# A change to a kernel

A Trainium2 kernel in Tile. Each change is traced through the code before it is run; then its result is given, and at the end why.

## The inputs

From the reference program:

~~~python
D_MODEL = 2048
BATCH = 1
SEQ = 256
DEPTH = 2
DEC_BATCH = 8
DEC_SEQ = 1
PAST_LEN = 2048
PAGE_SIZE = 128
N_MIXERS = 2
EXPAND = 2
D_INNER = EXPAND * D_MODEL
CONV_WIDTH = 3
GROUP_SIZE = 16
N_GROUPS = D_INNER // GROUP_SIZE
STATE_DIM = 64
SCAN_CHUNK = 128
N_CONV_LAYERS = (DEPTH + 1) // N_MIXERS
N_SSM_LAYERS = DEPTH // N_MIXERS
EPS = 1e-6
kernel_name = "hybrid_shortconv_s5_decode_step"
~~~

The reference program's inputs, by name, type and shape:

~~~text
x_prompt: float32 [1, 256, 2048]
x_sample: float32 [8, 1, 2048]
state_conv: float32 [1, 8, 2, 4096]
state_ssm_re: float32 [1, 8, 256, 64]
state_ssm_im: float32 [1, 8, 256, 64]
conv_norm: float32 [1, 2048]
conv_w_in: float32 [1, 2048, 16384]
conv_w: float32 [1, 3, 4096]
conv_w_out: float32 [1, 4096, 2048]
ssm_norm: float32 [1, 2048]
ssm_w_in: float32 [1, 2048, 8192]
ssm_a_re: float32 [1, 256, 64]
ssm_a_im: float32 [1, 256, 64]
ssm_log_dt: float32 [1, 256]
ssm_b_re: float32 [1, 256, 64, 16]
ssm_b_im: float32 [1, 256, 64, 16]
ssm_c_re: float32 [1, 256, 16, 64]
ssm_c_im: float32 [1, 256, 16, 64]
ssm_d: float32 [1, 4096]
ssm_w_glu: float32 [1, 4096, 4096]
ssm_b_glu: float32 [1, 4096]
ssm_w_out: float32 [1, 4096, 2048]
final_norm: float32 [2048]
~~~

## The kernel

This version passes the check below. Parts that the changes do not touch are left out, as marked.

~~~python
import math
from contextlib import ExitStack
import concourse.bass as bass
import concourse.tile as tile
from concourse import mybir
from concourse.masks import make_identity
from concourse._compat import with_exitstack
F32 = mybir.dt.float32
F32R = mybir.dt.float32r
I32 = mybir.dt.int32
AF = mybir.ActivationFunctionType
ALU = mybir.AluOpType
PSUM = bass.MemoryType.PSUM
DRAM = bass.MemoryType.DRAM
D = 2048
DI = 4096
KD = D // 128
KI = DI // 128
NS = 8
LC = 4
NCH = 64
NP = LC * NCH
T = NP + NS
CB = NCH + NS
G = 256
SD = 64
GS = 16
EPS = 1e-6
GB = 64
SWAP = list(range(16, 32)) + list(range(16))
class Lag:
    def __init__(self, us):
        self.us = us
class Stream:
    def __init__(self):
        self.slots, self.now, self.t = [], 0, 0.0
        self.procs, self.sides, self.hooks = [], [], {}
        self.credit = 0.0
        self.fills, self.extra = [], 0.0
        self.between = []
    def spawn(self, gen, wait):
        self.procs.append([self.now + wait, 0.0, gen])
    def side(self, gen):
        self.sides.append([self.now, gen])
    def at(self, slot, fn, *args):
        self.hooks.setdefault(slot, []).append((fn, args))
    def run_procs(self):
        again = True
        while again:
            again = False
            for p in list(self.procs):
                while p in self.procs and p[0] <= self.now and p[1] <= self.t:
                    try:
                        y = next(p[2])
# ... lines 55 to 58 left out
                    except StopIteration:
                        self.procs.remove(p)
                        again = True
    def fill(self, fn):
        self.fills.append(fn)
    def pop_fill(self):
        if self.fills:
            self.fills.pop(0)()
    def run_sides(self, us):
        us += self.extra
        self.credit = min(self.credit + us, us)
        for p in list(self.sides):
            while p in self.sides and p[0] <= self.now and self.credit > 0:
                try:
                    y = next(p[1])
# ... lines 74 to 79 left out
    def go(self, load, conv_h, conv_l, matmuls, ready, first, budget):
        n, u, fresh = len(self.slots), 0, True
        while u < n or self.procs or self.sides:
            if u < n and fresh:
                load(u + 6)
# ... lines 85 to 93 left out
            self.run_sides(budget(u) if go else 3.0)
            while self.fills:
                self.pop_fill()
            self.now += 1
# ... lines 98 to 108 left out
):
    nc = tc.nc
    PE, V, A, P = nc.tensor, nc.vector, nc.scalar, nc.gpsimd
    mult, add, sub = ALU.mult, ALU.add, ALU.subtract
    wq, mq = nc.sync, nc.sync
    const = ctx.enter_context(tc.tile_pool(name="const", bufs=1))
    dram = ctx.enter_context(tc.tile_pool(name="dram", bufs=1, space=DRAM))
    psm = ctx.enter_context(tc.tile_pool(name="psm", bufs=4, space=PSUM))
    pss = ctx.enter_context(tc.tile_pool(name="pss", bufs=2, space=PSUM))
    ident = const.tile([128, 128], F32, name="ident")
    make_identity(nc, ident)
    ones = const.tile([128, 128], F32, name="ones")
    P.memset(ones, 1.0)
    vecs = const.tile([128, 80], F32, name="vecs")
    g_conv, g_ssm, g_fin, bglu = vecs[:, 0:16], vecs[:, 16:32], vecs[:, 32:48], vecs[:, 48:80]
    Rn = const.tile([128, T], F32, name="Rn")
    acc = const.tile([128, T], F32, name="acc")
    lam4 = const.tile([128, 2, G], F32, name="lam4")
    gmask = const.tile([128, 2], F32, name="gmask")
    lam1 = const.tile([128, 2, G], F32, name="lam1")
    x_d = dram.tile([KD, 128, T], F32, name="x_d")
    x1_d = dram.tile([KD, 128, T], F32, name="x1_d")
    z_d = dram.tile([KI, 128, T], F32, name="z_d")
    u_d = dram.tile([KI, 128, T], F32, name="u_d")
    y_d = dram.tile([KI, 128, T], F32, name="y_d")
    vt_d = dram.tile([KI, 128, 4, 128], F32, name="vt_d")
    yt_d = dram.tile([KI, 128, 8, LC, GS], F32, name="yt_d")
    tt_d = dram.tile([KI, 128, 4, 64], F32, name="tt_d")
    bp_d = dram.tile([128, G, GS], F32, name="bp_d")
    cp_d = dram.tile([128, G, GS], F32, name="cp_d")
    h0_d = dram.tile([128, NS, G], F32, name="h0_d")
    wraw = ctx.enter_context(tc.tile_pool(name="wraw", bufs=3))
    wsp = ctx.enter_context(tc.tile_pool(name="wsp", bufs=4))
    s0p = ctx.enter_context(tc.tile_pool(name="s0p", bufs=1))
    s0 = s0p.tile([128, KI, T], F32R, name="s0")
# ... lines 144 to 146 left out
    def load_raw(i, parts=1, between=lambda: None):
        if i < len(run.slots) and run.slots[i]["m"] == 0:
            s = run.slots[i]
            raw = wraw.tile([128, 8, 256], F32, name="raw")
            w, kq, c0 = s["w"], s["kq"], s["c0"]
            src = w[kq * 1024:(kq + 1) * 1024, c0:c0 + 256].rearrange("(k p) n -> p k n", p=128)
            for m in range(parts):
                cols = slice(m * 256 // parts, (m + 1) * 256 // parts)
                wq.dma_start(raw[:, :, cols], src[:, :, cols])
                if m == 0:
                    between()
            raws[i] = raws[i + 1] = raw
    def conv_h(i):
        if i < len(run.slots):
            m = run.slots[i]["m"]
            whs[i] = wsp.tile([128, 8, 128], F32R, name="wh")
            A.activation(whs[i], raws[i][:, :, m * 128:(m + 1) * 128], AF.Copy)
    def conv_l(i):
        if i < len(run.slots):
            m = run.slots[i]["m"]
            wls[i] = wsp.tile([128, 8, 128], F32R, name="wl", bufs=3)
            parts = 2 if n_ssm <= i < n_glu else 1
            for p in range(parts):
                k = slice(p * 8 // parts, (p + 1) * 8 // parts)
                run.fill(lambda k=k: V.tensor_tensor(wls[i][:, k], raws[i][:, k, m * 128:(m + 1) * 128], whs[i][:, k], op=sub))
            if parts == 1:
                run.pop_fill()
    live = [0]
    def evacuate(gen, main):
        yield from gen
        live[0] -= main
    def ready(s):
        return (s["kq"] > 0 or live[0] < 4 or "ps" in s["group"]) and s.get("ready", lambda: True)()
    def matmuls(i):
        s = run.slots[i]
        g = s["group"]
        kq, nkq, m, H, L = s["kq"], s["nkq"], s["m"], s["H"], s["L"]
        if kq == 0:
            live[0] += "ps" not in g
            g["acc"][m] = (psm if "ps" not in g else pss).tile([128, 512], F32, name=g.get("ps", "acc_ps"))
        ps = g["acc"][m][:, :T]
        wh, wl = whs.pop(i), wls.pop(i)
        for k in range(8):
            kt = kq * 8 + k
            first, last = kt == 0, kt == nkq * 8 - 1
            PE.matmul(ps, wh[:, k, :], H(kt), start=first, stop=False)
            PE.matmul(ps, wh[:, k, :], L(kt), start=False, stop=False)
            if i > 1:
                PE.matmul(ps, wl[:, k, :], H(kt), start=False, stop=last)
            if run.between and k % 2 == 0:
                run.between.pop(0)()
        if i <= 1:
            for k in range(8):
                PE.matmul(ps, wl[:, k, :], H(k), start=False, stop=False)
                if run.between and k % 2 == 0:
                    run.between.pop(0)()
            while i == 1 and run.between:
                run.between.pop(0)()
        if kq == nkq - 1:
            spawn(evacuate(g["done"](2 * g["pair"] + m, ps), "ps" not in g), 1)
    def group(w, c0, pair, nkq, H, L, done, kqs=None, g=None, ready=None):
        g = g or dict(acc={}, done=done, pair=pair)
        for kq in (range(nkq) if kqs is None else kqs):
            for m in range(2):
                s = dict(w=w, kq=kq, c0=c0, m=m, nkq=nkq, H=H, L=L, group=g)
                if ready is not None:
                    s["ready"] = lambda kq=kq: ready(kq)
                run.slots.append(s)
        return g
    def split(x_ap, H, L, scale=None):
        if scale is None:
            A.activation(H, x_ap, AF.Copy)
            V.tensor_tensor(L, x_ap, H, op=sub)
        else:
            A.activation(H, x_ap, AF.Copy, scale=scale)
            V.scalar_tensor_tensor(L, x_ap, scale, H, op0=mult, op1=sub)
    def rstd_from(pool, ssum, out, names):
        p, n = out.shape
        v, r, t = (pool.tile([p, n], F32, name=i) for i in names)
        V.tensor_scalar(v, ssum, 1.0 / D, EPS, op0=mult, op1=add)
        A.activation(t, v, AF.Sqrt)
        V.reciprocal(r, t)
        V.tensor_tensor(t, r, r, op=mult)
        V.tensor_tensor(t, t, v, op=mult)
        V.tensor_scalar(t, t, -0.5, 1.5, op0=mult, op1=add)
        V.tensor_tensor(out, r, t, op=mult)
    def rstd_bcast(pool):
        ps = pss.tile([128, 512], F32, name="ps_a")
        PE.matmul(ps[:, :T], ones, acc, start=True, stop=True)
        rstd_from(pool, ps[:, :T], Rn, ("t1", "cv", "zr"))
    def square_into(pool, x_ap, first):
        if first:
            A.activation(acc, x_ap, AF.Square)
        else:
            sq = pool.tile([128, T], F32, name="zr")
            A.activation(sq, x_ap, AF.Square)
            V.tensor_tensor(acc, acc, sq, op=add)
    xgH, xgL = (lambda kt: s0[:, kt, :]), (lambda kt: s0[:, KD + kt, :])
    conv_ctx = ExitStack()
    enter = lambda name, bufs: conv_ctx.enter_context(tc.tile_pool(name=name, bufs=bufs))
    cc = enter("convc", 1)
    cw = cc.tile([128, 96], F32, name="cw")
    R2 = cc.tile([128, T], F32, name="R2")
    ncp = cc.tile([128, 2, KI], F32, name="ncp")
    nus = cc.tile([128, NS, KI], F32, name="nus")
    cs = cc.tile([128, KI, NS], F32, name="cs")
    wk = enter("convwk", 2)
    st_p = tc.tile_pool(name="start", bufs=1)
    sp = st_p.__enter__()
    xin = [sp.tile([128, D], F32, name=f"xin{i}") for i in range(2)]
    xsm = sp.tile([NS, D], F32, name="xsm")
    xT = sp.tile([128, KD, T], F32, name="xT")
    vr = sp.tile([16, 128], F32, name="vr")
    vr2 = sp.tile([64, 128], F32, name="vr2")
    cr = sp.tile([96, 128], F32, name="cr")
    scn = sp.tile([128, 4, 128], F32, name="scn")
    ss0 = sp.tile([128, 3], F32, name="ss0")
    P.memset(ss0, 1.0)
    vec_rows = lambda g: (g.rearrange("o d -> (o d)") if len(g.shape) == 2 else g).rearrange("(k p) -> k p", p=128)
    def load_x(a, b):
        cols = slice(a * 128, b * 128)
        for h in range(2):
            wq.dma_start(xin[h][:, cols], x_prompt[0, h * 128:(h + 1) * 128, cols])
    copies = []
    def x_tile(kt):
        ps = pss.tile([128, 512], F32, name="ps_a" if kt % 2 else "ps_b")
        ks = slice(kt * 128, (kt + 1) * 128)
        for h in range(2):
            out = ps[:, :NP].rearrange("p (s c) -> p c s", s=LC)[:, h * 32:(h + 1) * 32, :]
            PE.transpose(out, xin[h][:, ks], ident)
        PE.transpose(ps[:, 256:T], xsm[:, ks], ident[:NS, :NS])
        A.activation(xgH(kt), ps[:, :T], AF.Copy, scale=g_conv[:, kt:kt + 1])
        if copies:
            A.activation(*copies.pop(), AF.Copy)
        V.scalar_tensor_tensor(xgL(kt), ps[:, :T], g_conv[:, kt:kt + 1], xgH(kt), op0=mult, op1=sub)
        if kt % 2:
            copies.append((xT[:, kt, :], ps[:, :T]))
        else:
            V.tensor_copy(xT[:, kt, :], ps[:, :T])
    epoch = [0]
    def start_rest():
        A.activation(*copies.pop(), AF.Copy)
        wq.dma_start(vr2[0:16], vec_rows(ssm_norm))
        wq.dma_start(vr2[16:32], vec_rows(final_norm))
        wq.dma_start(vr2[32:64], b_glu.rearrange("o (k p) -> (o k) p", p=128))
        wq.dma_start(cr, conv_w.rearrange("o r (k p) -> (o r k) p", p=128))
        for jh in range(8):
            mq.dma_start(scn[jh * 16:jh * 16 + 16].rearrange("p j n -> p (j n)"),
                         state_conv.rearrange("o b r d -> (o b r) d")[:, jh * 512:(jh + 1) * 512])
        for h in range(2):
            junk = sp.tile([128, D], F32, name="junk")
            A.activation(junk, xin[h], AF.Square, accum_out=ss0[:, h:h + 1])
            yield 1
        junk = sp.tile([128, D], F32, name="junk")
        A.activation(junk[:NS], xsm, AF.Square, accum_out=ss0[:NS, 2:3])
        yield 1
        r3 = sp.tile([128, 3], F32, name="r3")
        rstd_from(sp, ss0, r3, ("n0", "n1", "n2"))
        dg = sp.tile([128, 2, 128], F32, name="dg")
        dgs = sp.tile([NS, NS], F32, name="dgs")
        for h in range(2):
            V.tensor_scalar(dg[:, h], ident, r3[:, h:h + 1], None, op0=mult)
        V.tensor_scalar(dgs, ident[:NS, :NS], r3[:NS, 2:3], None, op0=mult)
        yield 1
        ps = pss.tile([128, 512], F32, name="ps_a")
        for h in range(2):
            out = ps[:, :NP].rearrange("p (s c) -> p c s", s=LC)[:, h * 32:(h + 1) * 32, :]
            PE.matmul(out, ones, dg[:, h], start=True, stop=True)
        PE.matmul(ps[:, 256:T], ones[:NS, :], dgs, start=True, stop=True)
        ps2 = pss.tile([128, 512], F32, name="ps_b")
        PE.transpose(ps2[:, :96], cr, ident[:96, :96])
        PE.transpose(ps2[:, 96:160], vr2, ident[:64, :64])
        A.activation(Rn, ps[:, :T], AF.Copy)
        V.tensor_tensor(R2, Rn, Rn, op=mult)
        V.tensor_copy(cw, ps2[:, :96])
        V.tensor_copy(vecs[:, 16:80], ps2[:, 96:160])
        epoch[0] = 1
        yield 1
        mq.dma_start(ncv_sample[0, :, 0, :], state_conv[0, :, 1, :])
        for kt in range(KD):
            mq.dma_start(x_d[kt], xT[:, kt, :])
        ps = pss.tile([128, 512], F32, name="ps_b")
        for jl in range(4):
            PE.transpose(ps[:, jl * 128:(jl + 1) * 128], scn[:, jl, :], ident)
        yield 1
        sv = ps.rearrange("p (jl jh b r) -> p jh jl b r", jl=4, jh=8, r=2)
        by_tile = lambda t: t.rearrange("p (jh jl) -> p jh jl", jl=4)[:, :, :, None].to_broadcast([128, 8, 4, NS])
        cst = sp.tile([128, KI, NS], F32, name="cst")
        split_j = lambda t: t.rearrange("p (jh jl) b -> p jh jl b", jl=4)
        V.tensor_tensor(split_j(cs), sv[:, :, :, :, 0], by_tile(cw[:, 0:32]), op=mult)
        V.tensor_tensor(split_j(cst), sv[:, :, :, :, 1], by_tile(cw[:, 32:64]), op=mult)
        V.tensor_tensor(cs, cs, cst, op=add)
        st_p.__exit__(None, None, None)
        second_stage()
    yHL = [None, None]
    tabs = {}
    def second_stage():
        hla = enter("hla", 1)
        yHL[0] = [hla.tile([128, 16, T], F32R, name=f"ya{i}") for i in range(2)]
        tb = enter("tab", 1)
        tabs["lam"] = tb.tile([128, 2, 4, G], F32, name="lamT")
        tabs["F"] = tb.tile([128, 2, 4, G], F32, name="Ft")
        tabs["dcol"] = tb.tile([128, 128], F32, name="dcol")
        tabs["msk"] = tb.tile([128, LC], F32, name="msk")
        tabs["eye"] = tb.tile([128, LC, GS], F32, name="eye")
        pre_p = tc.tile_pool(name="pre", bufs=1)
        pr = pre_p.__enter__()
        left = [2]
        def finish(gen):
            yield from gen
            left[0] -= 1
            if left[0] == 0:
                pre_p.__exit__(None, None, None)
                hlb = enter("hlb", 1)
                yHL[1] = [hlb.tile([128, 16, T], F32R, name=f"yb{i}") for i in range(2)]
                side(table_chunks(enter("chunk", 1)))
        side(finish(tables(pr)))
        side(finish(state_layout(pr)))
    def tables(pr):
        lamT, Ft, dcol, msk, eye = (tabs[k] for k in ("lam", "F", "dcol", "msk", "eye"))
        nt = lambda name: pr.tile([128, 2, SD], F32, name=name)
        ar, ai = nt("ar"), nt("ai")
        mq.dma_start(ar, a_re[0].rearrange("(a g) p -> g a p", a=2))
        mq.dma_start(ai, a_im[0].rearrange("(a g) p -> g a p", a=2))
        ld = pr.tile([128, 2], F32, name="ld")
        ldr = pr.tile([2, 128], F32, name="ldr")
        mq.dma_start(ldr, log_dt.rearrange("o (a g) -> (o a) g", a=2))
        dr = pr.tile([128, 2, GS], F32, name="dr")
        mq.dma_start(dr, d_skip.rearrange("o (j gl h) -> (o j) gl h", gl=2, h=GS))
        ev = ident.rearrange("p (a s h) -> p a s h", a=2, h=GS)
        P.tensor_copy(eye, ev[:, 0])
        yield 2
        V.tensor_tensor(eye, eye, ev[:, 1], op=add)
        V.tensor_reduce(msk, eye, axis=mybir.AxisListType.X, op=add)
        gm = pr.tile([128, 2, LC], F32, name="gm")
        V.tensor_reduce(gm, ident.rearrange("p (s g h) -> p g s h", s=LC, g=2), axis=mybir.AxisListType.X, op=add)
        V.tensor_reduce(gmask, gm, axis=mybir.AxisListType.X, op=add)
        drr = pr.tile([128, 2, LC, GS], F32, name="drr")
        P.tensor_copy(drr, dr[:, :, None, :].to_broadcast([128, 2, LC, GS]))
        ps = pss.tile([128, 512], F32, name="ps_a")
        PE.transpose(ps[:, :2], ldr, ident[:2, :2])
        yield 1
        V.tensor_copy(ld, ps[:, :2])
        ps = pss.tile([128, 512], F32, name="ps_a")
        PE.transpose(ps[:, :128], drr.rearrange("j a s h -> j (a s h)"), ident)
        yield 1
        V.tensor_copy(dcol, ps[:, :128])
        M = 12582912.0
        def exp_(out, x, shape, tag):
            k, r, q = (pr.tile(shape, F32, name=f"e{tag}{i}") for i in range(3))
            ki = pr.tile(shape, I32, name=f"e{tag}i")
            c1 = C_T if shape[-1] > 2 else C_S
            V.tensor_scalar(k, x, 1.4426950408889634, M, op0=mult, op1=add)
            V.tensor_scalar(k, k, M, None, op0=sub)
            V.tensor_scalar(k, k, -126.0, 127.0, op0=ALU.max, op1=ALU.min)
            yield 3 * c1
            V.scalar_tensor_tensor(r, k, -0.693359375, x, op0=mult, op1=add)
            V.scalar_tensor_tensor(r, k, 2.12194440e-4, r, op0=mult, op1=add)
            V.tensor_scalar(q, r, 1.0 / 5040, None, op0=mult)
            yield 3 * c1
            for c in (1.0 / 720, 1.0 / 120, 1.0 / 24, 1.0 / 6, 0.5, 1.0):
                V.scalar_tensor_tensor(q, q, c, r, op0=add, op1=mult)
                yield c1
            V.tensor_scalar(k, k, 127.0, 8388608.0, op0=add, op1=mult)
            V.tensor_copy(ki, k)
            V.scalar_tensor_tensor(out, q, 1.0, ki.bitcast(F32), op0=add, op1=mult)
            yield 3 * c1
        dt = pr.tile([128, 2], F32, name="dt")
        yield from exp_(dt, ld, [128, 2], "d")
        zr, zi = nt("zr"), nt("zi")
        dtb = dt[:, :, None].to_broadcast([128, 2, SD])
        V.tensor_tensor(zr, ar, dtb, op=mult)
        V.tensor_tensor(zi, ai, dtb, op=mult)
        yield 2.00 * C_T
        er = nt("er")
        yield from exp_(er, zr, [128, 2, SD], "z")
        n, r, r2, sn, co, sg = nt("n"), nt("r"), nt("r2"), nt("sn"), nt("co"), nt("sg")
        V.tensor_scalar(n, zi, 1.0 / math.pi, M, op0=mult, op1=add)
        V.tensor_scalar(n, n, M, None, op0=sub)
        V.scalar_tensor_tensor(r, n, -3.140625, zi, op0=mult, op1=add)
        V.scalar_tensor_tensor(r, n, -9.67502593994140625e-4, r, op0=mult, op1=add)
        V.scalar_tensor_tensor(r, n, -1.509957990978376432e-7, r, op0=mult, op1=add)
        yield 5.00 * C_T
        V.tensor_scalar(sg, n, 0.5, M, op0=mult, op1=add)
        V.tensor_scalar(sg, sg, M, -2.0, op0=sub, op1=mult)
        V.tensor_tensor(sg, sg, n, op=add)
        V.tensor_tensor(sg, sg, sg, op=mult)
        V.tensor_scalar(sg, sg, -2.0, 1.0, op0=mult, op1=add)
        yield 5.00 * C_T
        V.tensor_tensor(er, er, sg, op=mult)
        V.tensor_tensor(r2, r, r, op=mult)
        yield 2.00 * C_T
# ... lines 439 to 456 left out
        def cmul(orr, oi, xr, xi, yr, yi):
            V.tensor_tensor(t1, xr, yr, op=mult)
            V.tensor_tensor(t2, xi, yi, op=mult)
            V.tensor_tensor(orr, t1, t2, op=sub)
            yield 3.00 * C_T
            V.tensor_tensor(t1, xr, yi, op=mult)
            V.tensor_tensor(t2, xi, yr, op=mult)
            V.tensor_tensor(oi, t1, t2, op=add)
            yield 3.00 * C_T
# ... lines 466 to 485 left out
        def spread(re, im, dst):
            w = pr.tile([128, 2, 2, 4, 2, 16], F32, name="spr")
# ... lines 488 to 493 left out
            ps = pss.tile([128, 512], F32, name="ps_a")
# ... lines 495 to 505 left out
    def state_layout(pr):
        for which, (re, im, dst) in enumerate(((b_re, b_im, bp_d), (c_re, c_im, cp_d))):
            for a2 in range(2):
                bo = pr.tile([128, 128, GS], F32, name="bo")
                bn = [pr.tile([128, 1024], F32, name=f"bn{c}") for c in range(2)]
# ... lines 511 to 514 left out
                for hq in range(4):
                    bw = pr.tile([128, 4, 4, 2, 16], F32, name="bw", bufs=2)
# ... lines 517 to 520 left out
                    ps = pss.tile([128, 512], F32, name="ps_b")
# ... lines 522 to 528 left out
        for a2 in range(2):
            ho = pr.tile([128, NS, 128], F32, name="bo")
            hn = [pr.tile([128, NS, SD], F32, name=f"bn{c}") for c in range(2)]
# ... lines 532 to 534 left out
            for bq in range(2):
                hw = pr.tile([128, 4, 4, 2, 16], F32, name="bw", bufs=2)
# ... lines 537 to 540 left out
                ps = pss.tile([128, 512], F32, name="ps_b")
# ... lines 542 to 547 left out
    def table_chunks(ck):
        lamT, Ft, dcol, msk, eye = (tabs[k] for k in ("lam", "F", "dcol", "msk", "eye"))
        full = [128, 8, LC, GS]
        def by_rows(d, t):
            dv = d.rearrange("(s g h) q n -> g s h (q n)", s=LC, g=2)
            for g in range(2):
                mq.dma_start(dv[g], t[g * 64:g * 64 + 64])
        def load(j):
            bp = ck.tile([128, 8, GS], F32, name="bp", bufs=2)
            cp = ck.tile([128, 8, GS], F32, name="cp", bufs=2)
            mq.dma_start(bp, bp_d[:, 8 * j:8 * j + 8, :])
            mq.dma_start(cp, cp_d[:, 8 * j:8 * j + 8, :])
            return bp, cp
        def products(j, X0, Y, vt):
            mq.dma_start(yt_d[j], Y[:, :, 1:5, :])
            by_rows(vt_d[j], vt.rearrange("p q n -> p (q n)"))
            pk = pss.tile([128, 512], F32, name="ps_a")
            pkv = pk[:, :256].rearrange("p (q n) -> p q n", q=4)
            for g in range(8):
                PE.matmul(pkv[(g % 2) * 64:(g % 2) * 64 + 64, g // 2, :],
                          X0[:, g].rearrange("p s h -> p (s h)"),
                          Y[:, g, 0:4, :].rearrange("p s h -> p (s h)"), start=True, stop=True)
            return pkv
        def toeplitz(j, pkv):
            tt = ck.tile([128, 4, 64], F32, name="tt")
            V.tensor_tensor(tt, eye.rearrange("p s h -> p (s h)")[:, None, :].to_broadcast([128, 4, 64]),
                            dcol[:, 4 * j:4 * j + 4, None].to_broadcast([128, 4, 64]), op=mult)
            yield 0.33
            for s in range(LC):
                V.scalar_tensor_tensor(tt[:, :, 16 * s:], pkv[:, :, :64 - 16 * s], msk[:, s:s + 1],
                                       tt[:, :, 16 * s:], op0=mult, op1=add)
                yield 0.35 - 0.07 * s
            by_rows(tt_d[j], tt.rearrange("p q n -> p (q n)"))
        nxt = load(0)
        yield 3
        prev = None
        for j in range(KI):
            bp, cp = nxt
            g8 = slice(8 * j, 8 * j + 8)
            if j + 1 < KI:
                nxt = load(j + 1)
            tab = lambda t, half: t[:, half, :, g8].rearrange("p s g -> p g s")[:, :, :, None].to_broadcast(full)
            row = lambda t: t[:, :, None, :].to_broadcast(full)
            sh = ck.tile([128, 2, 8, GS], F32, name="shf")
            V.stream_shuffle(sh[:, 0], bp, SWAP)
            V.stream_shuffle(sh[:, 1], cp, SWAP)
            yield 0.45
            X = ck.tile(full, F32, name="X")
            V.tensor_tensor(X, tab(Ft, 0), row(bp), op=mult)
            yield 0.6
            m = ck.tile(full, F32, name="mt")
            V.tensor_tensor(m, tab(Ft, 1), row(sh[:, 0]), op=mult)
            yield 0.6
            V.tensor_tensor(X, X, m, op=add)
            yield 0.6
            pkv = products(j - 1, *prev) if j else None
            yield 1
            X0 = ck.tile(full, F32, name="X0")
            A.activation(X0, row(X[:, :, 3, :]), AF.Copy)
            ps = pss.tile([128, 512], F32, name="ps_b")
            for q in range(4):
                PE.transpose(ps[:, q * 128:(q + 1) * 128],
                             X[:, 2 * q:2 * q + 2].rearrange("p g s h -> p (g s h)"), ident)
            Y = ck.tile([128, 8, 5, GS], F32, name="Y", bufs=2)
            A.activation(Y[:, :, 0, :], cp, AF.Copy)
            V.tensor_tensor(Y[:, :, 1:5, :], tab(lamT, 0), row(cp), op=mult)
            yield 0.6
            m = ck.tile(full, F32, name="mt")
            V.tensor_tensor(m, tab(lamT, 1), row(sh[:, 1]), op=mult)
            yield 0.6
            V.tensor_tensor(Y[:, :, 1:5, :], Y[:, :, 1:5, :], m, op=sub)
            yield 0.6
            if j:
                yield from toeplitz(j - 1, pkv)
            vt = ck.tile([128, 4, 128], F32, name="vt")
            A.activation(vt.rearrange("p q n -> p (q n)"), ps, AF.Copy)
            prev = (X0, Y, vt)
        yield 1
        pkv = products(KI - 1, *prev)
        yield 1
        yield from toeplitz(KI - 1, pkv)
    CP0 = 2 * NCH
    UW = CP0 + T
    t1s, ues, cvs = {}, {}, {}
    def conv_c(j, ps):
        while epoch[0] < 1:
            yield 1
        t1s[j] = wk.tile([128, T], F32, name="t1")
        V.tensor_tensor(t1s[j], ps, R2, op=mult)
    def conv_v(j, ps):
        ue = wk.tile([128, UW], F32, name="ue")
        halves = lambda a: ue[:, a:a + 128].rearrange("p (a c) -> p a c", a=2)
        P.memset(halves(0)[:, :, 0:1], 0.0)
        V.tensor_tensor(ue[:, CP0:], ps, t1s.pop(j), op=mult)
        yield 1
        last = halves(CP0 + 128)
        A.activation(halves(0)[:, :, 1:], last[:, :, 0:63], AF.Copy)
        A.activation(ncp[:, :, j:j + 1], last[:, :, 63:64], AF.Copy)
        A.activation(nus[:, :, j], ue[:, CP0 + NP:], AF.Copy)
        cvs[j] = cv = wk.tile([128, T], F32, name="cv")
        V.tensor_scalar(cv, ue[:, CP0:], cw[:, 64 + j:65 + j], None, op0=mult)
        V.tensor_tensor(cv[:, NP:], cv[:, NP:], cs[:, j, :], op=add)
        yield 1
        V.scalar_tensor_tensor(cv[:, :NP], ue[:, 64:64 + NP], cw[:, 32 + j:33 + j], cv[:, :NP], op0=mult, op1=add)
        V.scalar_tensor_tensor(cv[:, :NP], ue[:, 0:NP], cw[:, j:j + 1], cv[:, :NP], op0=mult, op1=add)
        yield 1
        V.tensor_tensor(cv, cv, Rn, op=mult)
    def conv_z(j, ps):
        zr = wk.tile([128, T], F32, name="zr")
        V.tensor_tensor(zr, ps, Rn, op=mult)
        yield 1
        A.activation(zr, zr, AF.Silu)
        yield 1
        V.tensor_tensor(cvs[j], cvs[j], zr, op=mult)
    def conv_b(j, ps):
        cv = cvs.pop(j)
        V.tensor_tensor(cv, ps, cv, op=mult)
        yield 1
        while yHL[j // 16] is None:
            yield 1
        H, L = yHL[j // 16][0][:, j % 16, :], yHL[j // 16][1][:, j % 16, :]
        A.activation(H, cv, AF.Copy)
        yield 1
        V.tensor_tensor(L, cv, H, op=sub)
    def conv_states():
        o = wk.tile([128, UW], F32, name="ue")[:, :384].rearrange("p (i n) -> p i n", i=3)
        ps = pss.tile([128, 512], F32, name="ps_a")
        PE.transpose(ps[:64, :128], ncp.rearrange("p r j -> p (r j)"), ident)
        for i in range(2):
            PE.transpose(ps[:, 128 + i * 128:256 + i * 128],
                         nus[:, i * 4:i * 4 + 4, :].rearrange("p b j -> p (b j)"), ident)
        yield 1
        A.activation(o[:64, 0, :], ps[:64, :128], AF.Copy)
        A.activation(o[:, 1:3, :].rearrange("p i n -> p (i n)"), ps[:, 128:384], AF.Copy)
        yield 1
        mq.dma_start(ncv_prompt[0, 0].rearrange("r (j p) -> (r j) p", p=128), o[:64, 0, :])
        for i in range(2):
            for b in range(4):
                mq.dma_start(ncv_sample[0, i * 4 + b, 1, :].rearrange("(j p) -> j p", p=128),
                             o[b * 32:(b + 1) * 32, 1 + i, :])
    xrs = {}
    def conv_out(n, ps):
        x1 = wk.tile([128, T], F32, name="cv")
        V.tensor_tensor(x1, ps, xrs.pop(n), op=add)
        split(x1, xgH(n), xgL(n), g_ssm[:, n:n + 1])
        yield 1
        mq.dma_start(x1_d[n], x1)
        square_into(wk, x1, n == 0)
        if n == KD - 1:
            yield 1
            rstd_bcast(wk)
            epoch[0] = 2
            while run.sides:
                yield 1
            ssm_stage()
    def load_res(src, pool, name):
        def go(n):
            xrs[n] = pool().tile([128, T], F32, name=name)
            mq.dma_start(xrs[n], src[n])
            return
            yield
        return go
# ... lines 710 to 713 left out
    n_conv_in = len(run.slots)
    cH = lambda kt: yHL[kt // 16][0][:, kt % 16, :]
    cL = lambda kt: yHL[kt // 16][1][:, kt % 16, :]
    res = load_res(x_d, lambda: wk, "t1")
    for jp in range(KD // 2):
# ... lines 719 to 723 left out
    NB = G // GB
    TB = GB // 8
    NSL = 83
# ... lines 727 to 729 left out
    def ssm_stage():
        conv_ctx.close()
        ss["ybp"] = ctx.enter_context(tc.tile_pool(name="ybp", bufs=1))
        ss["yb"] = ss["ybp"].tile([128, KI, T], F32, name="yb32")
        ss["sw"] = sw = ctx.enter_context(tc.tile_pool(name="sw", bufs=2))
        ss["S1"] = sw.tile([128, NSL, GB], F32, name="S1", bufs=1)
        ss["uct"] = sw.tile([128, 8, CB], F32, name="uct", bufs=1)
        ss["sv_p"] = tc.tile_pool(name="sv", bufs=1)
        ss["sv"] = sv = ss["sv_p"].__enter__()
        ss["S0"] = sv.tile([128, NSL, GB], F32, name="S0")
        ss["ucv"] = sv.tile([128, 8, CB], F32, name="ucv")
# ... lines 741 to 750 left out
    def pair_rows(i):
        return u_d[2 * i:2 * i + 2].rearrange("j (jl x) t -> x (j jl) t", x=2 * GS)
    def by_group(dst, src):
        for g in range(2):
            A.activation(dst[:, :, g, :], src, AF.Copy, scale=gmask[:, g:g + 1])
    def u_out(j, ps):
        while "sw" not in ss:
            yield 1
        ut = ss["sw"].tile([128, T], F32, name="ut")
        V.tensor_tensor(ut, ps, Rn, op=mult)
        yield 1
        mq.dma_start(u_d[j], ut)
        u_done[0] = j + 1
    def z_out(j, ps):
        zt = ss["sw"].tile([128, T], F32, name="zt", tag="ut")
        A.activation(zt, ps, AF.Copy)
        yield 1
        zq.dma_start(z_d[j], zt)
    vl, tl = {}, {}
    vm, vd, tm = [0], [0], [0]
    def v_load():
        for i in range(NC2):
            while u_done[0] < 2 * i + 2 or vm[0] < i:
                yield 1
            rows = pair_rows(i)
# ... lines 776 to 778 left out
            at = run.t + U_LAG
            while vd[0] < i:
                yield 1
            vt = ss["sv"].tile([128, 2, 4, 128], F32, name="vt")
            mq.dma_start(vt, vt_d[2 * i:2 * i + 2].rearrange("j p q n -> p j q n"))
            vl[i] = (vt, max(at, run.t + 4.0))
    def v_proc():
        for q in range(NB):
            S = ss[f"S{q % 2}"]
            for i in range(q * TB // 2, (q + 1) * TB // 2):
                while i not in vl or run.t < vl[i][1]:
                    yield 1
                vt, _ = vl.pop(i)
                ub = ss["sv"].tile([128, 8, 2, CB], F32, name="ub")
                by_group(ub, ss["ucv"])
                vm[0] = i + 1
                yield V_MASK
                while q >= 2 and tw_done[0] <= i - TB:
                    yield 1
                for jj in range(2):
                    g0 = (2 * i + jj - q * TB) * 8
                    for h in range(2):
                        ps = pss.tile([128, 512], F32, name="ps_a")
                        for k in range(2):
                            PE.matmul(ps[:, k * 2 * CB:(k + 1) * 2 * CB], vt[:, jj, 2 * h + k, :],
                                      ub[:, jj * 4 + 2 * h + k].rearrange("p a c -> p (a c)"), start=True, stop=True)
                        spawn(v_evac(S, ps, g0 + 4 * h), 1)
                    run.extra += 0.96
                    if jj == 0:
                        yield 1
                vd[0] = i + 1
            while q >= 2 and tw_done[0] < (q - 1) * TB // 2:
                yield 1
            mq.dma_start(S[:, 0:NS, :], h0_d[:, :, q * GB:(q + 1) * GB])
            yield 1
            v_done[0] = q + 1
    def v_evac(S, ps, g):
        A.activation(S[:, NS + 1:NS + 1 + CB, g:g + 4].rearrange("p c g -> p g c"),
                     ps[:, :4 * CB].rearrange("p (g c) -> p g c", c=CB), AF.Copy)
        return
        yield
    def split_pool():
        while tw_done[0] < (NB - 1) * TB // 2:
            yield 1
        ss["sv_p"].__exit__(None, None, None)
        ss["lp"] = ctx.enter_context(tc.tile_pool(name="lp", bufs=1))
        ss["L"] = ss["lp"].tile([128, KI, T], F32R, name="l0")
    def scan_proc():
        sw = ss["sw"]
        for q in range(NB):
            while v_done[0] <= q:
                yield 1
            S = ss[f"S{q % 2}"]
            gs = slice(q * GB, (q + 1) * GB)
            a4 = lam4[:, :, gs]
            for c in range(1, NCH):
                cur, nxt, sh = NS + c, NS + c + 1, 81 + c % 2
                pr = sw.tile([128, 2, GB], F32, name="prod", bufs=1)
# ... lines 837 to 845 left out
            sh8 = sw.tile([128, NS, GB], F32, name="sh8", tag="big", bufs=1)
# ... lines 847 to 858 left out
    def state_out(q, S):
        sw, bank = ss["sw"], "ps_a" if q < NB - 1 else "ps_b"
        gs = slice(q * GB, (q + 1) * GB)
        so = sw.tile([128, 4, 2, SD], F32, name="so", tag="big", bufs=1)
        sp = sw.tile([GB, 2, SD], F32, name="sp", **(dict(tag="ut") if q < NB - 1 else dict(tag="ubt", bufs=1)))
        ps = pss.tile([128, 512], F32, name=bank)
# ... lines 865 to 867 left out
        ps2 = pss.tile([128, 512], F32, name="ps_b")
# ... lines 869 to 880 left out
    def tw_load():
        for i in range(NC2):
            while u_done[0] < 2 * i + 2 or tm[0] < i:
                yield 1
            rows = pair_rows(i)
# ... lines 886 to 889 left out
            yt = ss["sw"].tile([128, 2, 8, LC, GS], F32, name="yt", bufs=T_BUFS)
            mq.dma_start(yt, yt_d[two].rearrange("j p g s h -> p j g s h"))
            tt = ss["sw"].tile([128, 2, 4, 64], F32, name="tt", bufs=T_BUFS)
            mq.dma_start(tt, tt_d[two].rearrange("j p q n -> p j q n"))
            tl[i] = (yt, tt, run.t + U_LAG)
    def tw_proc():
        sw = ss["sw"]
        for q in range(NB):
            S = ss[f"S{q % 2}"]
            for i in range(q * TB // 2, (q + 1) * TB // 2):
                while i not in tl or run.t < tl[i][2]:
                    yield 1
                yt, tt, _ = tl.pop(i)
                ub = sw.tile([128, 8, 2, CB], F32, name="ubt", bufs=1)
# ... lines 904 to 906 left out
                if i == q * TB // 2:
                    while scan_done[0] <= q:
                        yield 1
                    if q < NB - 1:
                        spawn(state_out(q, S), 0)
                yo = sw.tile([128, 8, CB], F32, name="yo")
                g0 = (2 * i - q * TB) * 8
                for p in range(2):
                    ps = pss.tile([128, 512], F32, name="ps_b")
                    for jl in (2 * p, 2 * p + 1):
                        a = (jl % 2) * 2 * CB
                        for jj in range(2):
                            PE.matmul(ps[jj * 64:jj * 64 + 64, a:a + 2 * CB], tt[:, jj, jl, :],
                                      ub[:, jj * 4 + jl].rearrange("p g c -> p (g c)"), start=True, stop=False)
                        for gl in range(2):
                            for jj in range(2):
# ... lines 923 to 949 left out
    for half, done in ((0, u_out), (1, z_out)):
        for jp in range(KI // 2):
            group(ssm_w_in[0], half * DI + jp * 256, jp, 2, xgH, xgL, done)
    bH, bL = (lambda kt: s0[:, kt, :]), (lambda kt: ss["L"][:, kt, :])
    g_split = [0]
    def split4(kts):
        for kt in kts:
            while y_done[0] <= kt or "L" not in ss or g_split[0] < kt:
                yield 1
            split(ss["yb"][:, kt, :], bH(kt), bL(kt))
            g_split[0] = kt + 1
    zts = {}
    g_out = [0]
    def glu_in(j):
        while y_done[0] < (j + 1 if j < 2 else KI) or g_out[0] < j - 1:
            yield 1
        zt = ss["sw"].tile([128, T], F32, name="zt", tag="ut" if j < 2 else "yt")
# ... lines 967 to 970 left out
        sz = ss["sw"].tile([128, T], F32, name="sz", tag="big" if j < 2 else "tt", bufs=1 if j < 2 else None)
# ... lines 972 to 977 left out
    def glu_out(j, ps):
        while j not in zts:
            yield 1
        sg = ss["sw"].tile([128, T], F32, name="sg", tag="yo")
        A.activation(sg, ps, AF.Sigmoid, bias=bglu[:, j:j + 1])
        yield 1
        V.tensor_tensor(ss["yb"][:, j, :], zts.pop(j), sg, op=mult)
        g_out[0] = j + 1
# ... lines 986 to 1007 left out
    def token_sums(a, c):
        for h, n in ((0, 128), (1, 128), (2, NS)):
            PE.matmul(outs["ssq"][:n, c + h:c + h + 1], a[:, h * 128:h * 128 + n], ones[:, 0:1], start=True, stop=True)
    def ssm_out(n, ps):
        sw = ss["sw"]
        if n == 0:
            ybf = ss["yb"].rearrange("p k t -> p (k t)")
            outs["p"] = ybf[:, 0:2 * D].rearrange("p (h d) -> p h d", h=2)
            outs["s"] = ybf[:NS, 2 * D:3 * D]
            outs["one"] = sw.tile([128, 1], F32, name="one", tag="uct", bufs=1)
        if n == KD - 1:
            outs["ssq"] = pss.tile([128, 512], F32, name="ps_b")
            token_sums(acc, 0)
        x2 = sw.tile([128, T], F32, name="yn", tag="tt")
        V.tensor_tensor(x2, ps, xrs.pop(n), op=add)
        xg = sw.tile([128, T], F32, name="xg", tag="ut")
        V.tensor_scalar(xg, x2, g_fin[:, n:n + 1], None, op0=mult)
        if n == 0:
            A.activation(acc, x2, AF.Square)
        else:
            sq = sw.tile([128, T], F32, name="sq", tag="ubt", bufs=1)
            A.activation(sq, x2, AF.Square)
            if n < KD - 1:
                V.tensor_tensor(acc, acc, sq, op=add)
                if n == KD - 2:
                    A.activation(outs["one"], ones[:, 0:1], AF.Sqrt)
            else:
                token_sums(sq, 3)
        if n < KD - 1:
            yield 1
        tp = pss.tile([128, 512], F32, name="ps_a")
        for h in range(2):
            PE.transpose(tp[:, h * 128:(h + 1) * 128], xg[:, h * 128:(h + 1) * 128], ident)
        PE.transpose(tp[:NS, 256:384], xg[:, NP:], ident)
        if n < KD - 1:
            yield 1
        ns = slice(n * 128, (n + 1) * 128)
        A.activation(outs["p"][:, :, ns], tp[:, :256].rearrange("p (h n) -> p h n", h=2), AF.Copy)
        A.activation(outs["s"][:, ns], tp[:NS, 256:384], AF.Copy)
    def split_out(kts):
        for kt in kts:
            split(ss["yb"][:, kt, :], bH(kt), bL(kt))
        return
        yield
    res2 = load_res(x1_d, lambda: ss["sw"], "yt")
    for jp in range(KD // 2):
        a = len(run.slots)
        group(ssm_w_out[0], jp * 256, jp, 4, bH, bL, ssm_out)
        for m in range(2):
            run.at(a + 3 + m, res2, 2 * jp + m)
        if jp == 0:
            for kq in range(4):
                for m in range(2):
                    run.at(a + 2 * kq - 2 + m, split_out, range(kq * 8 + m * 4, kq * 8 + m * 4 + 4))
    n_ssm, n_glu = n_conv_in + 64, n_conv_in + 64 + 128
    U_LAG, Y_ST, Y_LD, T_BUFS = 8.0, 11.0, 10.0, 2
    V_MASK, T_MASK, Y_POOL = 1, 1, 5
    C_T, C_S, zq, lq = 0.3, 0.2, P, mq
    B_CONV, B_OUT, B_U, B_Z = 1.1, 1.3, 1.35, 1.65
    ctx.enter_context(tc.manual_schedule())
    A.dma_start(vr, vec_rows(conv_norm))
    A.activation(ss0[:, 2:3], ss0[:, 2:3], AF.Copy)
    load_x(0, 4)
    wq.dma_start(xsm, x_sample.rearrange("b o d -> (b o) d"))
    load_x(4, 8)
    load_raw(0, 2, lambda: load_x(8, 16))
    load_raw(2)
    load_raw(4)
    ps = pss.tile([128, 512], F32, name="ps_a")
    PE.transpose(ps[:, :16], vr, ident[:16, :16])
    V.tensor_copy(vecs[:, 0:16], ps[:, :16])
    for kt in range(8):
        x_tile(kt)
        if kt == 5:
            conv_h(0)
        if kt == 6:
            conv_l(0)
    conv_h(1)
    tiles = [(lambda kt=kt: x_tile(kt)) for kt in range(8, KD)]
    ch, cl = (lambda i: lambda: conv_h(i)), (lambda i: lambda: conv_l(i))
    run.between = tiles[0:2] + [cl(1)] + tiles[2:4] + [ch(2)] + tiles[4:6] + [cl(2)] + tiles[6:8] + [ch(3), ch(4), cl(3)]
    spawn(start_rest(), 2)
    run.go(load_raw, conv_h, conv_l, matmuls, ready, 2, lambda u: B_CONV if u < n_conv_in else B_OUT if u < n_ssm else B_U if u < n_ssm + 64 else B_Z)
    sw = ss["sw"]
    ps = outs["ssq"]
    rt, ssq = (sw.tile([128, 3], F32, name=n, tag=t, bufs=1) for n, t in (("rt", "big"), ("ssq", "S1")))
    P.memset(ssq, 1.0)
    V.tensor_copy(ssq[:, 0:2], ps[:, 0:2])
    V.tensor_copy(ssq[:NS, 2:3], ps[:NS, 2:3])
    V.tensor_tensor(ssq[:, 0:2], ssq[:, 0:2], ps[:, 3:5], op=add)
    V.tensor_tensor(ssq[:NS, 2:3], ssq[:NS, 2:3], ps[:NS, 5:6], op=add)
    rstd_from(sw, ssq, rt, ("yo", "yt", "ut"))
    yp = y_prompt.rearrange("o (c s) d -> (o s) c d", s=LC)
    o01, osm = outs["p"], outs["s"]
    for h, c0, c1, eng in ((0, 0, 512, V), (0, 1024, 2048, A), (0, 512, 1024, V), (1, 0, 1024, V), (1, 1024, 2048, A)):
        cols = slice(c0, c1)
        if eng is V:
            V.tensor_scalar(o01[:, h, cols], o01[:, h, cols], rt[:, h:h + 1], None, op0=mult)
        else:
            A.activation(o01[:, h, cols], o01[:, h, cols], AF.Copy, scale=rt[:, h:h + 1])
    for h, c0, c1 in ((0, 0, 512), (0, 512, 1024), (0, 1024, 2048), (1, 0, 1024), (1, 1024, 2048)):
        for s in range(2):
            wq.dma_start(yp[2 * h + s, :, c0:c1], o01[s * NCH:(s + 1) * NCH, h, c0:c1])
    V.tensor_scalar(osm, osm, rt[:NS, 2:3], None, op0=mult)
    wq.dma_start(y_sample.rearrange("b o d -> (b o) d"), osm)
_INS = ["x_prompt", "x_sample", "state_conv", "state_ssm_re", "state_ssm_im",
        "conv_norm", "conv_w_in", "conv_w", "conv_w_out",
        "ssm_norm", "ssm_w_in", "ssm_a_re", "ssm_a_im", "ssm_log_dt", "ssm_b_re", "ssm_b_im",
        "ssm_c_re", "ssm_c_im", "ssm_d", "ssm_w_glu", "ssm_b_glu", "ssm_w_out", "final_norm"]
_OUTS = [((1, 256, D), "float32"), ((8, 1, D), "float32"), ((1, 1, 2, DI), "float32"), ((1, 8, 2, DI), "float32"),
         ((1, 1, G, SD), "float32"), ((1, 1, G, SD), "float32"), ((1, 8, G, SD), "float32"), ((1, 8, G, SD), "float32")]
def kernel(**inputs):
    import numpy as _np
    import concourse.bacc as _bacc
    import concourse.tile as _tile
    from concourse import mybir as _mybir
    from concourse.bass_utils import run_bass_kernel_spmd as _run
    nc = _bacc.Bacc("TRN2", target_bir_lowering=False, num_devices=1)
    arrays, args = {}, []
    for name in _INS:
        a = _np.ascontiguousarray(inputs[name])
        arrays[f"in_{name}_dram"] = a
        args.append(nc.dram_tensor(f"in_{name}_dram", a.shape, _mybir.dt.from_np(a.dtype), kind="ExternalInput").ap())
    for i, (shape, dtype) in enumerate(_OUTS):
        dt = _mybir.dt.from_np(_np.dtype(dtype))
        args.append(nc.dram_tensor(f"out_{i}_dram", shape, dt, kind="ExternalOutput").ap())
    with _tile.TileContext(nc) as tc:
        tile_hybrid_conv_s5_step(tc, *args)
    r = _run(nc, [arrays], core_ids=[0])
    return tuple(r.results[0][f"out_{i}_dram"] for i in range(len(_OUTS)))
~~~

## The check

Each version is built for the chip and then run in the instruction-level simulator with its race detector on. The run must end, and the outputs must be finite and agree with the reference within bounds. A version can fail by a data race, a semaphore race, a deadlock, NaN or inf, wrong values, a read of memory that it has not written, or a refusal by the build. The simulator fills memory that was never written with NaN and refuses most reads of bytes that still belong to an earlier tile. Tile gives a tile its slot at its first write; tiles of one tag take their slots in the order in which the code first writes them, while other ready work may be reordered; a deadlock over slots is found when the kernel is built. The race detector takes semaphore waits and drains, with what follows from them, as order. Queue order serves between TensorE's matmuls and transposes, except in the row-tile case below; on another engine it does not order a compute instruction's write after an earlier compute instruction's read, whatever the distance. It also counts as data races, when nothing orders them, two engines on one PSUM bank and 32-partition quadrant, reads included; two matmuls from different row tiles of one tiling mode into one bank and quadrant; and two Pool instructions in which different Q7 cores both read or both write the same 16 partitions, the cores being counted from each operand's start partition. A wait on an engine's compute instruction covers its earlier compute instructions. Most reads of SBUF or PSUM bytes last written under another tensor's name are refused, padding included.

## Change 1, to the kernel above

~~~diff
--- before.py
+++ after.py
@@ -268,6 +268,10 @@
         for h in range(2):
             wq.dma_start(xin[h][:, cols], x_prompt[0, h * 128:(h + 1) * 128, cols])
     copies = []
+    idle = psm.tile([128, 512], F32, name="acc_ps")
+    def busy(n, cols):
+        for _ in range(n):
+            PE.matmul(idle[:, :cols], ones, ones[:, :cols], start=True, stop=True)
     def x_tile(kt):
         ps = pss.tile([128, 512], F32, name="ps_a" if kt % 2 else "ps_b")
         ks = slice(kt * 128, (kt + 1) * 128)
@@ -283,6 +287,8 @@
             copies.append((xT[:, kt, :], ps[:, :T]))
         else:
             V.tensor_copy(xT[:, kt, :], ps[:, :T])
+        if kt < 8:
+            busy(1, 64)
     epoch = [0]
     def start_rest():
         A.activation(*copies.pop(), AF.Copy)
@@ -307,7 +313,7 @@
         for h in range(2):
             V.tensor_scalar(dg[:, h], ident, r3[:, h:h + 1], None, op0=mult)
         V.tensor_scalar(dgs, ident[:NS, :NS], r3[:NS, 2:3], None, op0=mult)
-        yield 1
+        yield 2
         ps = pss.tile([128, 512], F32, name="ps_a")
         for h in range(2):
             out = ps[:, :NP].rearrange("p (s c) -> p c s", s=LC)[:, h * 32:(h + 1) * 32, :]
@@ -336,6 +342,7 @@
         V.tensor_tensor(split_j(cs), sv[:, :, :, :, 0], by_tile(cw[:, 0:32]), op=mult)
         V.tensor_tensor(split_j(cst), sv[:, :, :, :, 1], by_tile(cw[:, 32:64]), op=mult)
         V.tensor_tensor(cs, cs, cst, op=add)
+        epoch[0] = 1.5
         st_p.__exit__(None, None, None)
         second_stage()
     yHL = [None, None]
@@ -375,7 +382,7 @@
         mq.dma_start(dr, d_skip.rearrange("o (j gl h) -> (o j) gl h", gl=2, h=GS))
         ev = ident.rearrange("p (a s h) -> p a s h", a=2, h=GS)
         P.tensor_copy(eye, ev[:, 0])
-        yield 2
+        yield 6
         V.tensor_tensor(eye, eye, ev[:, 1], op=add)
         V.tensor_reduce(msk, eye, axis=mybir.AxisListType.X, op=add)
         gm = pr.tile([128, 2, LC], F32, name="gm")
@@ -635,6 +642,8 @@
         t1s[j] = wk.tile([128, T], F32, name="t1")
         V.tensor_tensor(t1s[j], ps, R2, op=mult)
     def conv_v(j, ps):
+        while epoch[0] < 1.5:
+            yield 1
         ue = wk.tile([128, UW], F32, name="ue")
         halves = lambda a: ue[:, a:a + 128].rearrange("p (a c) -> p a c", a=2)
         P.memset(halves(0)[:, :, 0:1], 0.0)
@@ -1073,6 +1082,7 @@
     load_raw(0, 2, lambda: load_x(8, 16))
     load_raw(2)
     load_raw(4)
+    busy(10, 128)
     ps = pss.tile([128, 512], F32, name="ps_a")
     PE.transpose(ps[:, :16], vr, ident[:16, :16])
     V.tensor_copy(vecs[:, 0:16], ps[:, :16])
~~~

### Trace

1. Hunks, in order.
 - `idle = psm.tile([128, 512], F32, name="acc_ps")` and `busy`: one more tile of tag `acc_ps` (4 banks), written by fp32 matmuls of `ones`.
 - `x_tile`: `busy(1, 64)` for kt < 8.
 - `start_rest`: a `yield 1` becomes `yield 2`, ahead of the `ps_a`/`ps_b` tiles.
 - `start_rest` end: `epoch[0] = 1.5` after `cs` is emitted.
 - `tables`: `yield 2` becomes `yield 6` after the copy into `eye`.
 - `conv_v`: waits until epoch is 1.5.
 - Start: `busy(10, 128)` before the `vr` transpose.

2. Operands of `busy`. `ones` is [128, 128] F32, written by `P.memset(ones, 1.0)`, so both operands have a writer. Output is `idle[:, :128]` or `idle[:, :64]`, 512 or 256 bytes of one 2 KiB bank. Both operands are fp32 in SBUF, as in `rstd_bcast`. Every matmul has start=True and stop=True, so no accumulation bits from before matter. Nothing reads `idle`, so stale or overwritten data has no consumer.

3. Does the extra `acc_ps` tile lock the ring? psm has 4 banks and pss has two tags of 2, which makes 8, unchanged. `idle` is first written in `busy(10, 128)`, ahead of every accumulator, and last written in `x_tile(7)`. The `run.between` tiles are kt 8 to 15 and skip `busy`. `run.go` starts after `x_tile(7)`, so accumulator c0 gets a second bank and a later one may take `idle`'s. No reader holds `idle`; its release needs only TensorE writes already ahead in the queue. The Trainium skill's PSUM page says matmuls complete in program order, so the reuse is ordered.

4. Bank conflict or zero-region damage? The Trainium skill states that `first_mm` clears only the bank it writes. `idle`'s bank is its own until released, and no VectorE or ScalarE instruction touches it. The small `vr` transpose goes to a `ps_a` bank, and its operands start at partition 0, as do those of `busy` and of the transposes in `x_tile`, so no two row tiles share a bank.

5. `start_rest` by trips, taking a yielded integer as a delay in `now` (lines 55 to 58 are left out). Spawned with wait 2: now 2 squares h=0, 3 h=1, 4 xsm, 5 `rstd_from` and `dg`, then 7 (formerly 6) writes `Rn`, `R2`, `cw` and sets epoch 1. Now 8 emits the `scn` transposes, and 9 emits `cs`, epoch 1.5 and `second_stage`.

6. Is `cs` read before it is written? The delay moves its write from 8 to 9. `V.tensor_tensor(cv[:, NP:], cv[:, NP:], cs[:, j, :], op=add)` sits in `conv_v` after the new wait, and epoch 1.5 follows the last `cs` write. `cw` and `R2` come at epoch 1. No early read remains.

7. Can the new wait stall for ever? Lines 710 to 713 are left out; the pops imply c, v, z, b for each pair. With nkq=2 the slots are c 0–3, v 4–7, z 8–11, b 12–15. `conv_c(0)` and `conv_c(1)` wait until 7, then finish and free two of `live`. `conv_v(0)` waits from 7 and `conv_v(1)` from 8, both to 9. At slot 8 `live` is 2, so z0 and z1 bring it to 4. `conv_v` ends at 12, so b0 may be held about one turn. The printed loop still does `self.now += 1`, and `start_rest` does not depend on `live`. It ends.

8. Rings of wk, 2 buffers. t1(0) and t1(1) are read at 9; t1(2) comes near slot 19. `cvs[0]` is set at 10, while `conv_z(0)` needs it at 13. cv(2) is asked for near 22, after `conv_b(0)`, which needs only `yHL[0]`, set at 9. There is no inversion.

9. `yield 6` in `tables`. `eye` is kept in `tb`, and its later in-place add comes after the copy in the same generator. `pre_p.__exit__` waits until `left[0] == 0`, whatever the length. What if `yHL[1]` comes too late? `conv_b(16)` holds cv(16) near slot 142, and `conv_v(18)` about eight slots later would ask for its buffer. The shift is five turns in all, from a start at 9, against more than 130 slots. Parts of `tables`, `state_layout` and `run_sides` are left out, so the margin cannot be counted; nothing printed shows it short.

10. Later uses of epoch: `conv_out` sets 2, above 1.5, and `conv_c` tests `< 1`. `conv_out` waits on `run.sides`, so later chunks delay `ssm_stage` and are not cut off.

11. Weighing. The riskiest new access is the shared `acc_ps` ring; it closes because the last `busy` precedes `run.go` and `idle` has no reader. The delayed `cs` closes on `while epoch[0] < 1.5`. The unseen side timing for `yHL[1]` is the residual risk. The forecast is a pass.

Verdict before the run: it passes the check (chance of passing: 88 in 100).

### Result

The version passed the check. It also gave the right result on a Trainium2 chip.

## Why change 1 passed

A near version read memory that it had not written, or went out of bounds:

~~~text
RuntimeError: Attempt to read data for sbuf tensor cs_107 (id: 19) accessed memory that's uninitialized
~~~

From that version to this one:

~~~diff
--- before.py
+++ after.py
@@ -343,4 +343,5 @@
         V.tensor_tensor(split_j(cst), sv[:, :, :, :, 1], by_tile(cw[:, 32:64]), op=mult)
         V.tensor_tensor(cs, cs, cst, op=add)
+        epoch[0] = 1.5
         st_p.__exit__(None, None, None)
         second_stage()
@@ -642,4 +643,6 @@
         V.tensor_tensor(t1s[j], ps, R2, op=mult)
     def conv_v(j, ps):
+        while epoch[0] < 1.5:
+            yield 1
         ue = wk.tile([128, UW], F32, name="ue")
         halves = lambda a: ue[:, a:a + 128].rearrange("p (a c) -> p a c", a=2)
~~~

The place most likely to break is the first read of `cs`. The changed `yield 2` in `start_rest` moves the lines that write `cs` from turn 8 to turn 9, taking a yielded number as turns. In the likely slot order the V matmuls of column tile 0 end at slot 6, so `conv_v(0)` starts at turn 7. Without the new wait it would emit `V.tensor_tensor(cv[:, NP:], cv[:, NP:], cs[:, j, :], op=add)` at turn 8, ahead of any write to `cs`.

Before the change the writes also fell on turn 8. `start_rest` was spawned first, so `run_procs` reached it before `conv_v(0)`, and that list order protected the read.

Now `while epoch[0] < 1.5` holds `conv_v`, and `epoch[0] = 1.5` stands after the last write to `cs`. The near version lacks exactly these lines, and its message names `cs_107` as uninitialized. The message does not name the reading instruction; it is likely this add of column tile 0.

The rule comes from the code and the message: Tile orders accesses as they are emitted, so a read emitted before its producer has no producer to wait on. The filler matmuls are harmless: nothing reads `idle`, and it has its own bank.

The trace in hindsight. Step 6 decided it, with step 5's count of turns: `cs` written at 9, `conv_v` released only afterwards. Step 6 did not work out that the ungated read falls on turn 8; the near version's message names no turn, but it shows that without the wait `cs` is read before it is written. Steps 5 and 7 rested on the left-out lines of `run_procs` and on an inferred slot order. Step 9 rested on left-out parts of `tables`, `state_layout` and `run_sides`. The result settles the doubts of steps 7 and 9: the held `conv_v` does not stall the kernel, and `yHL[1]` comes in time.

To carry over. When a yield is lengthened in a generator that writes a tile, recount the turn of that write against the first read in every other generator. Also check whether a flag, or only the order of spawning within one turn, keeps the write ahead.
